# Transformer-style block with bidirectional delta scan, then two convolution-attention layers

A Trainium2 kernel in raw Bass, and a series of changes to it. Each change is traced through the code, then its result is given.

Python calls fill five queues, PE, DVE, ACT, POOL and SP. Each signalled instruction on the first four adds one to its queue's semaphore and returns a mark, the pair of semaphore and count, and `emit` turns the marks handed to an instruction into `wait_ge` calls in front of it. On DVE, ACT and POOL every instruction after the first also waits for its own queue's previous one, while PE and SP rely on explicit marks alone. Weights stream through four RAW slots, are split into a high and a low half in SPL, and `products` multiplies them in three passes into PSUM banks. `tick` advances deferred generators between pieces, and TMP slots and banks carry the marks of their last users to the next one.

## The inputs

The reference program's inputs, by name, type and shape:

~~~text
x: float32 [1, 512, 1024]
c: float32 [1, 1024]
ctx: float32 [1, 256, 1024]
c_ctx: float32 [1024]
norm1_g: float32 [1, 1024]
norm2_g: float32 [1, 1024]
w_mod: float32 [1, 1024, 6144]
b_mod: float32 [1, 6144]
w_in: float32 [1, 1024, 2064]
conv_w: float32 [1, 3, 768]
q_norm_g: float32 [1, 64]
k_norm_g: float32 [1, 64]
a_log: float32 [1, 2, 4]
dt_bias: float32 [1, 2, 4]
o_norm_g: float32 [1, 64]
w_out: float32 [1, 1024, 1024]
w_ff1: float32 [1, 1024, 4096]
w_ff2: float32 [1, 4096, 1024]
p_2: float32 [2, 1, 512, 256]
g_ff1_2: float32 [2, 1024]
w_ff1_in_2: float32 [2, 1024, 5632]
w_ff1_out_2: float32 [2, 2816, 1024]
g_mix_2: float32 [2, 1024]
w_in_2: float32 [2, 1024, 4616]
b_f_2: float32 [2, 8]
w_attn_out_2: float32 [2, 512, 1024]
conv_w_2: float32 [2, 31, 512]
conv_b_2: float32 [2, 512]
g_conv_2: float32 [2, 512]
w_conv_out_2: float32 [2, 512, 1024]
w_out_2: float32 [2, 1024, 1024]
g_ff2_2: float32 [2, 1024]
w_ff2_in_2: float32 [2, 1024, 5632]
w_ff2_out_2: float32 [2, 2816, 1024]
g_ple_2: float32 [2, 1024]
w_ple_gate_2: float32 [2, 1024, 1024]
w_ple_proj_2: float32 [2, 256, 1024]
g_final_2: float32 [1024]
~~~

## The kernel

This version passes the check below. Parts that the changes do not touch are left out, as marked.

~~~python
from contextlib import ExitStack
import numpy as np
import concourse.bass as bass
import concourse.mybir as mybir
F32 = mybir.dt.float32
F32R = mybir.dt.float32r
BF16 = mybir.dt.bfloat16
ALU = mybir.AluOpType
AF = mybir.ActivationFunctionType
AX = mybir.AxisListType.X
KB = 1024
EPS = 1e-6
NEG = -1e30
class Bound:
    def activation(self, *a, **k):
        return lambda eng: eng.activation(*a, **k)
    def dma_start(self, *a, **k):
        return lambda eng: eng.dma_start(*a, **k)
    def matmul(self, *a, **k):
        return lambda eng: eng.matmul(*a, **k)
    def memset(self, *a, **k):
        return lambda eng: eng.memset(*a, **k)
    def reciprocal(self, *a, **k):
        return lambda eng: eng.reciprocal(*a, **k)
    def scalar_tensor_tensor(self, *a, **k):
        return lambda eng: eng.scalar_tensor_tensor(*a, **k)
    def tensor_copy(self, *a, **k):
        return lambda eng: eng.tensor_copy(*a, **k)
    def tensor_reduce(self, *a, **k):
        return lambda eng: eng.tensor_reduce(*a, **k)
    def tensor_scalar(self, *a, **k):
        return lambda eng: eng.tensor_scalar(*a, **k)
    def tensor_tensor(self, *a, **k):
        return lambda eng: eng.tensor_tensor(*a, **k)
    def tensor_tensor_scan(self, *a, **k):
        return lambda eng: eng.tensor_tensor_scan(*a, **k)
    def transpose(self, *a, **k):
        return lambda eng: eng.transpose(*a, **k)
BOUND = Bound()
class Queue:
    def __init__(self, sem, chain):
        self.sem, self.chain, self.n, self.ops = sem, chain, 0, []
    def __call__(self, fn, *marks, sig=True):
        marks = [m for m in marks if m is not None]
        if self.chain and self.n:
            marks.append((self.sem, self.n))
        self.ops.append((marks, fn(BOUND), (self.sem, 1) if sig else None))
        if sig:
            self.n += 1
        return (self.sem, self.n)
    def dma(self, fn, sem, *marks):
        self.ops.append(([m for m in marks if m is not None], fn(BOUND), (sem, 16)))
    def emit(self, eng):
        seen = {}
        for marks, fn, sig in self.ops:
            need = {}
            for s, v in marks:
                if seen.get(id(s), (s, 0))[1] < v:
                    need[id(s)] = (s, max(v, need.get(id(s), (s, 0))[1]))
            for k, (s, v) in need.items():
                eng.wait_ge(s, v)
# ... lines 62 to 65 left out
class Slots:
    def __init__(self, n):
        self.n, self.at, self.free, self.held = n, 0, [[] for _ in range(n)], set()
    def take(self):
        i = next(k % self.n for k in range(self.at, self.at + self.n) if k % self.n not in self.held)
        self.at = i + 1
        self.held.add(i)
        m, self.free[i] = self.free[i], []
        return i, m
    def give(self, i, *marks):
        self.held.discard(i)
        self.free[i] += marks
VCOLS = {}
_at = 0
# ... lines 80 to 84 left out
NV = _at
def build(nc, D, out):
    ctx = ExitStack()
    Z0 = 16512
    def sb(name, shape, dt, kb):
        off = Z0 + int(kb * KB)
        assert off % 32 == 0
        return nc.alloc_sbuf_tensor_at(name, shape, dt, offset=off)
    def sem(name):
        return ctx.enter_context(nc.semaphore(name))
    PE, DVE, ACT, POOL = (Queue(sem(n), n != "s_pe") for n in ("s_pe", "s_dve", "s_act", "s_pool"))
    SP = Queue(None, False)
    PS = ctx.enter_context(nc.psum_tensor("PS", [128, 8, 512], F32))
    XT = sb("XT", [128, 8, 512], F32, 0)
    HS = sb("HS", [128, 8, 2, 512], F32R, 16)
    RAW = sb("RAW", [128, 4, 1024], F32, 48)
    SPL = sb("SPL", [128, 4, 2, 1024], F32R, 64)
    ident = sb("ident", [128, 128], F32, 192)
    ones = sb("ones", [128, 128], F32, 192.5)
    onesbd = sb("onesbd", [128, 128], F32, 193)
    idb = sb("idb", [128, 128], BF16, 193.5)
    causal = sb("causal", [128, 128], BF16, 193.75)
    madd = sb("madd", [128, 2, 128], BF16, 194)
    TMP = sb("TMP", [128, 3, 512], F32, 194.5)
    ACC = sb("ACC", [128, 512], F32, 200.5)
    R = sb("R", [128, 512], F32, 202.5)
    VEC = sb("VEC", [128, NV], F32, 204.5)
    MOD = sb("MOD", [128, 48, 2], F32, 205.875)
    COL = sb("COL", [128, 5, 48], F32, 206.375)
    def vec(name, j=0, n=1):
        a = VCOLS[name][0] + j
        return VEC[:, a:a + n]
    def load(dst, src, name, *marks):
        s = sem(name)
        SP.dma(lambda e: e.dma_start(dst, src), s, *marks)
        return (s, 16)
    banks = [[] for _ in range(8)]
    held_banks = set()
    turn = [0, 0]
    def at_bank(*bs):
        m = []
        for b in bs:
            assert b not in held_banks
            held_banks.add(b)
            m += banks[b]
            banks[b] = []
        return m
    def pair():
        k = next(k for k in range(turn[0], turn[0] + 4)
                 if not {2 * (k % 4), 2 * (k % 4) + 1} & held_banks)
        turn[0] = k + 1
        b = 2 * (k % 4)
        return b, at_bank(b, b + 1)
    def single():
        k = next(k for k in range(turn[1], turn[1] + 8) if k % 8 not in held_banks)
        turn[1] = k + 1
        return k % 8, at_bank(k % 8)
    def free_bank(b, *marks):
        held_banks.discard(b)
        banks[b] += marks
# ... lines 145 to 151 left out
    def issue_load():
        i = len(loaded)
        src, nk, ncol = plan[i]
        s = i % 4
        dst = RAW[:, s, 0:nk * ncol]
        SP.dma(lambda e: e.dma_start(dst, src), ld[s], *raw_free[s])
        loaded.append((ld[s], 16 * (i // 4 + 1)))
# ... lines 159 to 171 left out
    def piece(src):
        i = used[0]
        assert plan[i][0] is src, (i, plan[i][1:])
        used[0] += 1
        while len(parts) < min(i + 4, len(plan)):
            issue_split()
        return i % 4, parts[i]
    def ff(j, n):
        return [(j + a, min(4, n - a)) for a in range(0, n, 4)]
    pieces_of = {}
    on_pool = set()
    def plan_pieces(key, src, nk, k0=0):
        out_ = []
        for a in range(0, nk, 4):
            b = min(4, nk - a)
            p = (src[:, k0 + a:k0 + a + b, :], b, 256)
            if key[0] == "mod" and key[1] >= 8:
                on_pool.add(len(plan))
            plan.append(p)
            out_.append(p)
        pieces_of[key] = out_
    def plan_one(key, src, nk, ncol):
        p = (src, nk, ncol)
        plan.append(p)
        pieces_of[key] = [p]
    W = D
    MODORD = list(range(8, 24))
# ... lines 199 to 215 left out
    def plan_ff(l, w1, w2):
        for a, b in C2:
            for j in range(a, b):
                plan_pieces((w1, l, j), W[w1][l, j], 8)
                plan_pieces((w1, l, 11 + j), W[w1][l, 11 + j], 8)
            for j in range(4):
                plan_pieces((w2, l, a, j), W[w2][l, j], 2 * (b - a), 2 * a)
# ... lines 223 to 240 left out
    PASSES = ((0, 0), (0, 1), (1, 0))
    behind, aside = [], []
    rate = [1]
    soon = []
    def tick(n=1):
        due, soon[:] = soon[:], []
        for fn in due:
            fn()
        for _ in range(n):
            for q in (behind, aside):
                if q and next(q[0], None) is None:
                    q.pop(0)
    def catch_up():
        while behind or aside or soon:
            tick()
    def products(key, uses, ncol=256):
        ps = pieces_of[key]
        done = [[None, None] for _ in uses]
        k0 = 0
        nb = max(1, ncol // 128)
        for pi, p in enumerate(ps):
            slot, (mark, hi, lo) = piece(p[0])
            w = (hi, lo)
            nk = p[1]
            first, final = pi == 0, pi == len(ps) - 1
            for u, (rhs, rmarks, cols, bks, bmarks) in enumerate(uses):
                for b in range(nb):
                    o = PS[0:min(128, ncol), bks[b], cols[0]:cols[1]] if ncol >= 128 else PS[0:ncol, bks[b], cols[0]:cols[1]]
                    for k in range(nk):
                        for x, y in PASSES:
                            st = first and k == 0 and (x, y) == (0, 0)
                            sp = final and k == nk - 1 and (x, y) == (1, 0)
                            l_ = w[x][:, k, b * 128:b * 128 + 128] if ncol >= 128 else w[x][:, k, 0:ncol]
                            r_ = rhs(k0 + k, y)
                            sig = (k == nk - 1 and (x, y) == (1, 0))
                            marks = [mark] if (u == 0 and b == 0 and k == 0 and (x, y) == (0, 0)) else []
                            if b == 0 and (x, y) == (0, 0) and rmarks:
                                marks.append(rmarks[k0 + k])
                            if st:
                                marks += bmarks
                            m = PE(lambda e, o=o, l_=l_, r_=r_, st=st, sp=sp: e.matmul(o, l_, r_, start=st, stop=sp),
                                   *marks, sig=sig)
                    if final:
                        done[u][b] = m
            spl_free[slot] = [m]
            k0 += nk
            tick(rate[0])
        return done
    def hs_rhs(T, n=512, c0=0):
        return lambda k, y: T[:, k, y, c0:c0 + n]
    def dense(key, rhs, rmarks, evac, ncol=256, banks_at=None):
        if banks_at is None:
            b, bm = pair() if ncol == 256 else single()
        else:
            b, bm = banks_at, at_bank(banks_at, banks_at + 1)
        d = products(key, [(rhs, rmarks, (0, 512), (b, b + 1), bm)], ncol)[0]
        for i in range(2 if ncol == 256 else 1):
            r = evac(i, PS[:, b + i, :] if ncol == 256 else PS[0:ncol, b + i, :], d[i])
            if r is not None:
                free_bank(b + i, *r)
        return d[-1] if ncol == 256 else d[0]
    def split_act(T, j, src, mark, wmarks=(), n=512, scale=1.0):
        m = ACT(lambda e: e.activation(T[:, j, 0, 0:n], src, AF.Copy), mark, *wmarks)
        return DVE(lambda e: e.tensor_tensor(T[:, j, 1, 0:n], src, T[:, j, 0, 0:n], ALU.subtract), m)
    def rsqrt_rows(dst, src, mark, scale):
        m = DVE(lambda e: e.tensor_scalar(dst, src, scale, EPS, ALU.mult, ALU.add), mark)
        m = ACT(lambda e: e.activation(dst, dst, AF.Sqrt), m)
        return DVE(lambda e: e.reciprocal(dst, dst), m)
    stat = {"acc": None}
    def stats_add(j, src, mark, acc=ACC, n=512):
        s, fm = tmp.take()
        t = TMP[:, s, 0:n]
        m = ACT(lambda e: e.activation(t, src, AF.Square), mark, *fm)
        if j == 0:
            m = DVE(lambda e: e.tensor_copy(acc[:, 0:n], t), m, stat["acc"])
        else:
            m = DVE(lambda e: e.tensor_tensor(acc[:, 0:n], acc[:, 0:n], t, ALU.add), m)
        tmp.give(s, m)
        return m
    def stats_end(mark, dst=R, acc=ACC, n=512, width=1024):
        b, bm = single()
        o = PS[:, b, 0:n]
        m = PE(lambda e: e.matmul(o, ones[:, :], acc[:, 0:n], start=True, stop=True), mark, *bm)
        stat["acc"] = m
        m = rsqrt_rows(dst[:, 0:n], o, m, 1.0 / width)
        free_bank(b, m)
        return m
    def prep(j, gname, T, mark, wmarks):
        m = ACT(lambda e: e.activation(T[:, j, 0, :], XT[:, j, :], AF.Copy, scale=vec(gname, j)), mark, *wmarks)
        m = DVE(lambda e: e.scalar_tensor_tensor(out=T[:, j, 1, :], in0=XT[:, j, :], scalar=vec(gname, j),
                                                 in1=T[:, j, 0, :], op0=ALU.mult, op1=ALU.subtract), m)
        return m, stats_add(j, XT[:, j, :], mark)
    C4 = sb("C4", [128, 8, 4], F32R, 207.375)
    CSI = sb("CSI", [128, 8, 2], F32, 207.5)
    SEL = sb("SEL", [4, 2], F32, 207.625)
    XC = sb("XC", [128, 8, 256], F32, 112)
    HC = sb("HC", [128, 8, 2, 256], F32R, 96)
# ... lines 338 to 348 left out
    m = ACT(lambda e: e.activation(C4[:, :, 0:2], CSI[:, :, :], AF.Copy), m)
    m_c4 = DVE(lambda e: e.tensor_tensor(C4[:, :, 2:4], CSI[:, :, :], C4[:, :, 0:2], ALU.subtract), m)
    m_sel = DVE(lambda e: e.tensor_tensor(SEL[:, :], ident[0:4, 0:2], ident[0:4, 2:4], ALU.add), m_id)
    mod_mark = {}
    def mod(j):
# ... lines 354 to 356 left out
        for p in pieces_of[("mod", j)]:
            slot, (mark, hi, lo) = piece(p[0])
            for k in range(p[1]):
                for x, w in enumerate((hi, lo)):
                    st, sp = k0 + k == 0 and x == 0, k0 + k == 7 and x == 1
                    done = PE(lambda e: e.matmul(PS[0:4, b, 0:256], C4[:, k0 + k, :], w[:, k, :], start=st, stop=sp),
                              mark, m_c4, *(bm if st else []), sig=(k == p[1] - 1 and x == 1))
            spl_free[slot] = [done]
            k0 += p[1]
            tick(rate[0])
        s, fm = tmp.take()
        row = TMP[0:4, s, 0:256]
        m = DVE(lambda e: e.tensor_copy(row, PS[0:4, b, 0:256]), done, *fm)
        def columns():
            for i in range(2):
                m2 = PE(lambda e: e.matmul(PS[:, b, 2 * i:2 * i + 2], row[:, 128 * i:128 * i + 128], SEL[:, :],
                                           start=True, stop=True), m, m_sel)
            tmp.give(s, m2)
            m3 = DVE(lambda e: e.tensor_tensor(MOD[:, 2 * j:2 * j + 2, :], PS[:, b, 0:4].rearrange("p (a c) -> p a c", c=2),
                                               vec("bmod", 2 * j, 2).unsqueeze(2).to_broadcast([128, 2, 2]), ALU.add), m2, m_vec)
            free_bank(b, m3)
            mod_mark[j] = m3
        soon.append(columns)
    RC = sb("RC", [128, 256], F32, 120)
    ACC2 = sb("ACC2", [128, 256], F32, 121)
    SCG = sb("SCG", [128, 8, 2], F32, 122)
    todo = list(range(16))
    for j in range(8):
        mod(j)
        for i in todo[:3] if j >= 2 else ():
# ... lines 387 to 391 left out
            if i == 7:
                m_r = stats_end(ms)
                stat["acc"] = None
    m_rc = stats_end(msc, RC, ACC2, 256)
    stat["acc"] = None
    catch_up()
    m = DVE(lambda e: e.tensor_scalar(SCG[:, :, :], MOD[:, 8:16, :], 1.0, None, ALU.add), mod_mark[7])
    m_sc = DVE(lambda e: e.tensor_tensor(SCG[:, :, :], SCG[:, :, :],
                                         vec("n1", 0, 8).unsqueeze(2).to_broadcast([128, 8, 2]), ALU.mult), m)
    def modulate(T, rows, rr, n, *marks):
        done, late = [], None
        for j, (x, gain, shift) in enumerate(rows):
# ... lines 404 to 408 left out
            def second(j=j, t=t, shift=shift, m=m, s=s):
                m2 = DVE(lambda e: e.scalar_tensor_tensor(out=T[:, j, 1, 0:n], in0=t, scalar=shift,
                                                          in1=T[:, j, 0, 0:n], op0=ALU.add, op1=ALU.subtract), m)
                tmp.give(s, m2)
                done.append(m2)
# ... lines 414 to 420 left out
    BR = sb("BR", [16, 768], F32, 185)
    TRI = sb("TRI", [128, 2, 128], F32, 184)
# ... lines 423 to 430 left out
    CT = sb("CT", [128, 5, 48], F32, 191)
# ... lines 432 to 434 left out
    G = {}
# ... lines 436 to 481 left out
    XD = sb("XD", [128, 6, 772], F32, 112)
    KBD = sb("KBD", [128, 2, 12, 128], F32, 153)
    QBD = sb("QBD", [128, 2, 8, 128], F32, 165)
    KTK = sb("KTK", [128, 2, 12, 128], F32, 173)
    VST = sb("VST", [128, 2, 12, 64], F32, 185)
    FT = sb("FT", [128, 2, 512], F32, 131)
    AQ = sb("AQ", [128, 4, 512], F32, 135)
    KT = sb("KT", [128, 768], F32, 143)
    VT = sb("VT", [128, 768], F32, 146)
    DZ = sb("DZ", [128, 2, 512], F32, 149)
# ... lines 492 to 498 left out
    def both_dense(j, evac):
        b, bm = pair()
        b2, bm2 = pair()
        d = products(("in", j), [(hs_rhs(HC, 256), hc_marks, (0, 256), (b2, b2 + 1), bm2),
                                 (hs_rhs(HS), hx_marks, (0, 512), (b, b + 1), bm)])
        for i in range(2):
            m1 = evac(i, PS[:, b2 + i, 0:256], d[0][i], True)
            m2 = evac(i, PS[:, b + i, :], d[1][i], False)
            free_bank(b2 + i, m1)
            free_bank(b + i, m2)
    CV = sb("CV", [128, 770], F32, 200.5)
    VB = sb("VB", [128, 12, 128], F32, 112)
    xd_marks = [[None, None] for _ in range(6)]
    cv_free = [hx_marks[-1], m_r, m_rc]
    def evac_xd(blk):
        def ev(i, ps, m, is_ctx):
            o = XD[:, blk + i, 515:771] if is_ctx else XD[:, blk + i, 1:513]
            r = ACT(lambda e: e.activation(o, ps, AF.Copy), m, hx_marks[-1], hc_marks[-1])
            xd_marks[blk + i][0 if is_ctx else 1] = r
            return [r] if False else r
        return ev
# ... lines 520 to 607 left out
    CS = sb("CS", [128, 2, 512], F32, 102)
    RT = sb("RT", [128, 3, 128], F32, 106)
# ... lines 610 to 664 left out
    def evac_kv(i, ps, m, is_ctx):
        T = (KT, VT)[i]
        o = T[:, 512:768] if is_ctx else T[:, 0:512]
        kv_marks.append(ACT(lambda e: e.activation(o, ps, AF.Copy), m))
        return kv_marks[-1]
# ... lines 670 to 679 left out
    def evac_to(T, blk, key):
        def ev(i, ps, m):
            func = AF.Silu if key == "z" else AF.Copy
            r = ACT(lambda e: e.activation(T[:, blk + i, :], ps, func), m)
            out_marks[(key, blk + i)] = r
            if key == "q":
                aside.append(head_norm(T[:, blk + i, :], 512, "qn", 0.125, r, ("q", blk + i)))
            return [r]
        return ev
# ... lines 689 to 694 left out
    PQK = sb("PQK", [128, 2, 2, 8, 128], F32, 16)
    YF = sb("YF", [128, 2, 2, 12, 128], F32, 96)
    OO = sb("OO", [128, 2, 8, 64], F32, 32)
    MSK = sb("MSK", [128, 2, 6, 128], BF16, 128)
    SETS = [[sb(f"st{a}{i}", [128, 4, 128], F32, base + 2 * i) for i in range(4)]
# ... lines 700 to 702 left out
    def bc_col(col, n=128):
        return col.unsqueeze(2).to_broadcast([128, col.shape[1], n])
    def bc_mat(mat, n=4):
        return mat.unsqueeze(1).to_broadcast([128, n, 128])
# ... lines 707 to 709 left out
    def inverse(a, dd, hp, q):
        E_, LT, T_, P_ = SETS[a]
        cs = slice(24 * dd + 12 * hp + 4 * q, 24 * dd + 12 * hp + 4 * q + 4)
        Y = YF[:, dd, hp, 4 * q:4 * q + 4, :]
        flat = lambda t: t.rearrange("p c n -> p (c n)")
        m = DVE(lambda e: e.tensor_tensor(P_[:, :, :], bc_mat(ident[:, :]), bc_col(gc[:, cs]), ALU.mult),
                *phase, *set_free[a])
        set_free[a] = []
        yield 1
        while starting or len(held_banks) > 4:
            yield 1
        starting.append(a)
        b1, bm = single()
        PE(lambda e: e.matmul(PS[:, b1, :], onesbd[:, :], flat(P_[:, :, :]), start=True, stop=False), m, *bm)
        m = PE(lambda e: e.matmul(PS[:, b1, :], idb[:, :], bc_mat(madd[:, dd, :]), start=False, stop=True), *m_bf)
        b3, bm = single()
        for c in range(4):
            k = KBD[:, hp, 4 * q + c, :]
            m3 = PE(lambda e, c=c, k=k: e.matmul(PS[:, b3, 128 * c:128 * c + 128], k, k, start=True, stop=True),
                    bd_marks[("k", hp)], *bm)
        yield 1
        m = DVE(lambda e: e.tensor_tensor(E_[:, :, :], PS[:, b1, :].rearrange("p (c n) -> p c n", n=128),
                                          bc_col(gc[:, cs]), ALU.subtract), m)
        free_bank(b1, m)
        m_e = ACT(lambda e: e.activation(E_[:, :, :], E_[:, :, :], AF.Exp), m)
        m = DVE(lambda e: e.tensor_tensor(P_[:, :, :], bc_mat(ident[:, :]), bc_col(beta[:, cs]), ALU.mult), m, m_beta)
        yield 1
        b2, bm = single()
        m2 = PE(lambda e: e.matmul(PS[:, b2, :], onesbd[:, :], flat(P_[:, :, :]), start=True, stop=True), m, *bm)
        if q < 2:
            b4, bm = single()
            for c in range(4):
                m4 = PE(lambda e, c=c: e.matmul(PS[:, b4, 128 * c:128 * c + 128], KBD[:, hp, 4 * q + c, :],
                                                QBD[:, hp, 4 * q + c, :], start=True, stop=True),
                        bd_marks[("q", hp)], *bm)
        yield 1
        m = DVE(lambda e: e.tensor_tensor(flat(LT[:, :, :]), flat(E_[:, :, :]), PS[:, b3, :], ALU.mult), m_e, m3)
        free_bank(b3, m)
        m = DVE(lambda e: e.tensor_tensor(flat(LT[:, :, :]), flat(LT[:, :, :]), PS[:, b2, :], ALU.mult), m2)
        free_bank(b2, m)
        if q < 2:
            o = PQK[:, dd, hp, 4 * q:4 * q + 4, :]
            mq = DVE(lambda e: e.tensor_tensor(flat(o), flat(E_[:, :, :]), PS[:, b4, :], ALU.mult), m4)
            free_bank(b4, mq)
            pq_marks[(dd, hp, q)] = mq
            m = mq
        starting.pop()
        def level(lv, mark):
            return POOL(lambda e: e.tensor_tensor(E_[:, :, :], LT[:, :, :], bc_mat(MSK[:, dd, lv, :]), ALU.mult), mark)
        m1 = POOL(lambda e: e.tensor_tensor(T_[:, :, :], LT[:, :, :], bc_mat(MSK[:, dd, 0, :]), ALU.mult), m, m_msk)
        my = DVE(lambda e: e.tensor_tensor(Y, bc_mat(ident[:, :]), T_[:, :, :], ALU.subtract), m1)
        ml = level(1, m)
        yield 1
        b1, bm = single()
        for c in range(4):
            m = PE(lambda e, c=c: e.transpose(PS[:, b1, 128 * c:128 * c + 128], Y[:, c, :], ident[:, :]), my, *bm)
        mt = ACT(lambda e: e.activation(flat(T_[:, :, :]), PS[:, b1, :], AF.Copy), m)
        free_bank(b1, mt)
        yield 1
        for lv in range(1, 6):
            b1, bm = single()
            for c in range(4):
                m = PE(lambda e, c=c, b1=b1: e.matmul(PS[:, b1, 128 * c:128 * c + 128], E_[:, c, :], T_[:, c, :],
                                                      start=True, stop=True), ml, mt, *bm)
            if lv < 5:
                ml = level(lv + 1, m)
            mp = ACT(lambda e, b1=b1: e.activation(flat(P_[:, :, :]), PS[:, b1, :], AF.Copy), m)
            free_bank(b1, mp)
            yield 1
            while len(held_banks) > 6:
                yield 1
            b2, bm = single()
            for c in range(4):
                m = PE(lambda e, c=c, b2=b2: e.matmul(PS[:, b2, 128 * c:128 * c + 128], P_[:, c, :], Y[:, c, :],
                                                      start=True, stop=True), mp, my, *bm)
            if lv < 5:
                b3, bm = single()
                for c in range(4):
                    m3 = PE(lambda e, c=c, b3=b3: e.matmul(PS[:, b3, 128 * c:128 * c + 128], Y[:, c, :], P_[:, c, :],
                                                           start=True, stop=True), *bm)
                mt = DVE(lambda e, b3=b3: e.tensor_tensor(flat(T_[:, :, :]), flat(T_[:, :, :]), PS[:, b3, :],
                                                          ALU.subtract), m3)
                free_bank(b3, mt)
                m = m3
            my = DVE(lambda e, b2=b2: e.tensor_tensor(flat(Y), flat(Y), PS[:, b2, :], ALU.subtract), m)
            free_bank(b2, my)
            yield 1
        set_free[a] = [my]
        y_marks[(dd, hp, q)] = my
    def alternate(streams):
        live = [s for s in streams]
        while live:
            live = [s for s in live if next(s, None) is not None]
    def chained(a, jobs):
        for j in jobs:
            yield from inverse(a, *j)
    SC = [[sb(f"sc{i}{k}", [128, 64], F32, 44 + i + 0.25 * k) for k in range(4)] for i in range(4)]
    VN = [sb(f"vn{i}", [128, 64], F32, 202.5 + 0.25 * i) for i in range(4)]
    m_o = DVE(lambda e: e.memset(OO[:, :, :, :], 0.0), *phase)
    o_marks = []
    def scan(i, dd, hp):
        S, VBc, RR, VE = SC[i]
        V2 = VN[i]
        ms = DVE(lambda e: e.memset(S[:, :], 0.0), *phase)
        order = [8, 9, 10, 11] + list(range(8)) if dd == 0 else [11, 10, 9, 8] + list(range(7, -1, -1))
        def beta_v(c, *marks):
            x = 24 * dd + 12 * hp + c
            return POOL(lambda e: e.tensor_scalar(VBc[:, :], VST[:, hp, c, :], beta[:, x:x + 1], None, ALU.mult), *marks)
        mv = beta_v(order[0], m_beta, bd_marks[("v", hp)], *phase)
        yield 1
        for n, c in enumerate(order):
            while (dd, hp, c // 4) not in y_marks:
                yield 1
            x = 24 * dd + 12 * hp + c
            latent = c < 8
            ym = y_marks[(dd, hp, c // 4)]
            b, bm = single()
            mk = PE(lambda e: e.matmul(PS[:, b, 0:64], KBD[:, hp, c, :], S[:, :], start=True, stop=True), ms, *bm)
            if latent:
                mk = PE(lambda e: e.matmul(PS[:, b, 64:128], QBD[:, hp, c, :], S[:, :], start=True, stop=True))
            mr = mfree = DVE(lambda e: e.scalar_tensor_tensor(out=RR[:, :], in0=PS[:, b, 0:64], scalar=bneg[:, x:x + 1],
                                                              in1=VBc[:, :], op0=ALU.mult, op1=ALU.add), mk, mv, m_bneg)
            if latent:
                o = OO[:, hp, c, :]
                mfree = DVE(lambda e: e.scalar_tensor_tensor(out=o, in0=PS[:, b, 64:128], scalar=egc[:, x:x + 1],
                                                             in1=o, op0=ALU.mult, op1=ALU.add), m_o)
            free_bank(b, mfree)
            if n < 11:
                mv = beta_v(order[n + 1], mr)
            yield 1
            b, bm = single()
            m = PE(lambda e: e.matmul(PS[:, b, 0:64], YF[:, dd, hp, c, :], RR[:, :], start=True, stop=True), mr, ym, *bm)
            mve = DVE(lambda e: e.tensor_scalar(VE[:, :], PS[:, b, 0:64], ed[:, x:x + 1], None, ALU.mult), m, m_col)
            if latent:
                mve = DVE(lambda e: e.tensor_copy(V2[:, :], PS[:, b, 0:64]), m)
            free_bank(b, mve)
            yield 1
            b, bm = single()
            m = PE(lambda e: e.matmul(PS[:, b, 0:64], KTK[:, hp, c, :], VE[:, :], start=True, stop=True), mve,
                   bd_marks[("t", hp)], *bm)
            if latent:
                m = PE(lambda e: e.matmul(PS[:, b, 64:128], PQK[:, dd, hp, c, :], V2[:, :], start=True, stop=True))
            ms = mo = DVE(lambda e: e.scalar_tensor_tensor(out=S[:, :], in0=S[:, :], scalar=etot[:, x:x + 1],
                                                           in1=PS[:, b, 0:64], op0=ALU.mult, op1=ALU.add), m)
            if latent:
                mo = DVE(lambda e: e.tensor_tensor(o, o, PS[:, b, 64:128], ALU.add))
                o_marks.append(mo)
            free_bank(b, mo)
            yield 1
    jobs = [(dd, hp, q) for n in range(3) for dd, q in ((0, (2, 0, 1)[n]), (1, (2, 1, 0)[n])) for hp in range(2)]
    alternate([chained(a, jobs[a::3]) for a in range(3)] + [scan(i, i // 2, i % 2) for i in range(4)])
    OD = sb("OD", [128, 2, 8, 2, 64], F32, 16)
    SQ = sb("SQ", [128, 16, 64], F32, 179)
    RO = sb("RO", [128, 16], F32, 183)
    gdn_end = [o_marks[-1], o_marks[-2], o_marks[-3], o_marks[-4]]
    dn_marks = []
    def delta_output():
# ... lines 867 to 876 left out
        for t in range(2):
            m = DVE(lambda e, t=t: e.tensor_tensor(odf[:, :, t, :], of,
                                                   vec("on", 0, 64).unsqueeze(1).to_broadcast([128, 16, 64]), ALU.mult), m)
            yield 1
        for hp in range(2):
            for q in range(2):
                b, bm = single()
                for c in range(4):
                    mm = PE(lambda e, c=c: e.transpose(
                        PS[:, b, 128 * c:128 * c + 128], OD[:, hp, 4 * q + c, :, :].rearrange("p t n -> p (t n)"),
                        ident[:, :]), m, *bm)
                for h in range(2):
                    s_ = slice(64 * h, 64 * h + 64)
                    a = PS[s_, b, :].rearrange("p (c n) -> p c n", n=128)[:, :, 64 * h:64 * h + 64]
                    z = DZ[s_, hp, 256 * q:256 * q + 256].rearrange("p (c n) -> p c n", n=64)
                    mz = DVE(lambda e, a=a, z=z: e.tensor_tensor(z, z, a, ALU.mult), mm)
                free_bank(b, mz)
# ... lines 894 to 897 left out
    PT = sb("PT", [128, 2, 6, 512], F32, 153)
    KD = sb("KD", [128, 2, 768], F32, 96)
    VK = VT[:, :].rearrange("p (t n) -> p t n", n=128)
    PB = sb("PB", [128, 4, 768], F32, 102)
    RT2 = sb("RT2", [128, 3, 128], F32, 177)
    SM = sb("SM", [128, 2, 6], F32, 178.5)
    DFT = sb("DFT", [128, 2, 4, 512], F32, 115)
    DFD = sb("DFD", [128, 256], F32, 185)
    GF = sb("GF", [128, 4, 2, 2, 128], F32, 96)
# ... lines 907 to 930 left out
        def over_sum():
            m2 = DVE(lambda e: e.reciprocal(sm, sm), m)
            p_marks[u] = DVE(lambda e: e.tensor_scalar(p, p, sm, None, ALU.mult), m2)
        scale_rows()
        unscaled.append(over_sum)
    def scale_rows():
        while unscaled:
            unscaled.pop()()
# ... lines 939 to 1022 left out
    def residual(j, ps, m, gain):
        g = gain
        x_marks[j] = DVE(lambda e: e.scalar_tensor_tensor(out=XT[:, j, :], in0=ps, scalar=g, in1=XT[:, j, :],
                                                          op0=ALU.mult, op1=ALU.add), m, x_marks[j])
        return x_marks[j]
    sts = [None]
    def ev_out(jp):
        def ev(i, ps, m):
            j = 2 * jp + i
            r = residual(j, ps, m, MOD[:, 16 + j, 0:1])
            sts[0] = stats_add(j, XT[:, j, :], r)
            return [r]
        return ev
# ... lines 1036 to 1043 left out
    FF = sb("FF", [128, 12, 2, 512], F32R, 96)
    HS2 = sb("HS2", [128, 8, 2, 512], F32R, 160)
    SA = sb("SA", [128, 4, 512], F32, 144)
# ... lines 1047 to 1049 left out
    def part(T, j, src, mark, wmarks):
        return split_act(T, j, src, mark, wmarks)
    def ev_relu(a, jp):
        def ev(i, ps, m):
            s, fm = tmp.take()
            t = TMP[:, s, :]
            m = DVE(lambda e: e.tensor_scalar(t, ps, 0.0, None, ALU.max), m, *fm)
            m2 = ACT(lambda e: e.activation(t, t, AF.Square), m)
            k = 2 * (jp - a) + i
            ff_marks[k] = part(FF, k, t, m2, ff_free)
            tmp.give(s, ff_marks[k])
            return [m]
        return ev
    def ev_ff_out(jp, last, gain, nxt_, T, hfree):
        def ev(i, ps, m):
            j = 2 * jp + i
            r = residual(j, ps, m, gain(j))
            if last:
                nx_marks[j], sts[0] = prep(j, nxt_, T, r, hfree) if nxt_ else (r, stats_add(j, XT[:, j, :], r))
            return [r]
        return ev
# ... lines 1071 to 1079 left out
    AS = sb("AS", [128, 4, 2, 512], F32R, 96)
    CP = sb("CP", [128, 4, 2, 512], F32R, 112)
    MS = sb("MS", [128, 8, 2, 512], F32R, 128)
    QQ = sb("QQ", [128, 4, 512], F32, 128)
    KK = sb("KK", [128, 4, 512], F32, 136)
    VV = sb("VV", [128, 4, 512], F32, 144)
    CA = sb("CA", [128, 4, 512], F32, 152)
    AP_ = sb("AP_", [128, 4, 542], F32, 160)
# ... lines 1088 to 1090 left out
    CW = sb("CW", [128, 132], F32, 191)
    SEL2 = sb("SEL2", [16, 18], F32, 191.625)
    CL = sb("CL", [16, 512], F32, 112)
    RH = sb("RH", [16, 2, 512], F32, 114)
    PTMP = sb("PTMP", [128, 512], F32, 118)
    RCV = sb("RCV", [128, 512], F32, 128)
    MG = sb("MG", [128, 4, 512], F32, 160)
    SM2 = sb("SM2", [128, 2, 6], F32, 191.75)
    PP = sb("PP", [128, 2, 2, 512], F32R, 96)
    PR = sb("PR", [128, 2, 512], F32, 104)
    def times_r(dst, ps, m, scale=None, *marks):
        if scale is None:
            return DVE(lambda e: e.tensor_tensor(dst, ps, R[0:dst.shape[0], :], ALU.mult), m, m_r, *marks)
        return DVE(lambda e: e.scalar_tensor_tensor(out=dst, in0=ps, scalar=scale, in1=R[:, :], op0=ALU.mult,
                                                    op1=ALU.mult), m, m_r, *marks)
    def swiglu(l, w1, w2, T, marks, nxt_, Tn, ff_wait, n_wait):
        nonlocal m_r
# ... lines 1108 to 1110 left out
        for ci, (a, bnd) in enumerate(C2):
            for j in range(a, bnd):
                sa = {}
                def ev_a(i, ps, m, j=j):
                    t = SA[:, 2 * (j % 2) + i, :]
                    m1 = times_r(t, ps, m, None, *sa_free)
                    sa[i] = ACT(lambda e: e.activation(t, t, AF.Silu), m1)
                    return [m1]
                def ev_b(i, ps, m, j=j):
                    s, fm = tmp.take()
                    t = TMP[:, s, :]
                    m1 = times_r(t, ps, m, None, *fm)
                    m2 = DVE(lambda e: e.tensor_tensor(t, t, SA[:, 2 * (j % 2) + i, :], ALU.mult), sa[i])
                    k = 2 * (j - a) + i
                    ff_marks[k] = part(FF, k, t, m2, free)
                    tmp.give(s, ff_marks[k])
                    return [m1]
                dense((w1, l, j), hs_rhs(T), marks, ev_a)
                last_in = dense((w1, l, 11 + j), hs_rhs(T), marks, ev_b)
            for j in range(4):
                last = dense((w2, l, a, j), hs_rhs(FF), list(ff_marks),
                             ev_ff_out(j, ci == 1, lambda q: 0.5, nxt_, Tn, n_wait + [last_in]))
# ... lines 1133 to 1136 left out
    for l in range(2):
# ... lines 1138 to 1142 left out
        m_s2 = load(SEL2[:, :], D["c_sel"], f"s_s2{l}", last)
        m_pd = POOL(lambda e: e.memset(AP_[:, :, 0:30], 0.0), last)
        ap_marks = [None] * 4
        def ev_ga(blk):
            def ev(i, ps, m):
                ap_marks[blk + i] = times_r(AP_[:, blk + i, 30:542], ps, m, None, *z)
                return [ap_marks[blk + i]]
            return ev
        def ev_gb(blk):
            def ev(i, ps, m):
                s, fm = tmp.take()
                t = TMP[:, s, :]
                m1 = times_r(t, ps, m, None, *fm)
                m2 = ACT(lambda e: e.activation(t, t, AF.Sigmoid), m1)
                o = AP_[:, blk + i, 30:542]
                m3 = DVE(lambda e: e.tensor_tensor(o, o, t, ALU.mult), m2, ap_marks[blk + i])
                tmp.give(s, m3)
                ap_marks[blk + i] = m3
                return [m1]
            return ev
        ca_marks = [None] * 4
        def conv31(blk):
            acc = CA[:, blk, :]
            w = lambda k: CW[:, 31 * blk + k:31 * blk + k + 1]
            m = DVE(lambda e: e.tensor_scalar(acc, AP_[:, blk, 0:512], w(0), CW[:, 124 + blk:125 + blk],
                                              ALU.mult, ALU.add), ap_marks[blk], m_pd, m_cw)
            yield 1
            for k in range(1, 31):
                m = DVE(lambda e, k=k: e.scalar_tensor_tensor(out=acc, in0=AP_[:, blk, k:k + 512], scalar=w(k), in1=acc,
                                                              op0=ALU.mult, op1=ALU.add), m)
                ca_marks[blk] = m
                yield 1
        def conv31_pool(blk):
            acc = CA[:, blk, :]
            w = lambda k: CW[:, 31 * blk + k:31 * blk + k + 1]
            m = POOL(lambda e: e.tensor_scalar(acc, AP_[:, blk, 0:512], w(0), CW[:, 124 + blk:125 + blk],
                                               ALU.mult, ALU.add), ap_marks[blk], m_pd, m_cw)
            for k in range(1, 31):
                m = POOL(lambda e, k=k: e.tensor_scalar(PTMP[:, :], AP_[:, blk, k:k + 512], w(k), None, ALU.mult))
                m = POOL(lambda e: e.tensor_tensor(acc, acc, PTMP[:, :], ALU.add))
            ca_marks[blk] = m
        for j in range(2):
            dense(("in2", l, 6 + j), hs_rhs(HS), hx, ev_ga(2 * j))
        for j in range(2):
            dense(("in2", l, 8 + j), hs_rhs(HS), hx, ev_gb(2 * j))
        conv31_pool(3)
        for blk in range(3):
            behind.append(conv31(blk))
        rate[0] = 3
        def ev_f(i, ps, m):
            m1 = times_r(C16[:, :], ps, m, None, *z)
            s, fm = tmp.take()
            t = TMP[0:16, s, :]
            m2 = DVE(lambda e: e.tensor_scalar(C16[:, :], C16[:, :], vec(f"bf_{l}")[0:16, :], None, ALU.add), m1)
            m2 = ACT(lambda e: e.activation(t, C16[:, :], AF.Abs), m2, *fm)
            m2 = ACT(lambda e: e.activation(t, t, AF.Exp, scale=-1.0), m2)
            m2 = ACT(lambda e: e.activation(t, t, AF.Ln, bias=1.0), m2)
            m2 = DVE(lambda e: e.scalar_tensor_tensor(out=t, in0=C16[:, :], scalar=0.0, in1=t, op0=ALU.min,
                                                      op1=ALU.subtract), m2)
            m2 = DVE(lambda e: e.tensor_tensor_scan(C16[:, :], ones[0:16, 0:1].to_broadcast([16, 512]), t, 0.0,
                                                    ALU.mult, ALU.add), m2)
            tmp.give(s, m2)
            c_mark.append(DVE(lambda e: e.tensor_scalar(CL[:, :], C16[:, :], SEL2[:, 0:1], SEL2[:, 1:2],
                                                        ALU.mult, ALU.add), m2, m_s2))
            return [m1]
# ... lines 1208 to 1210 left out
        def ev_qk(T, blk, scale, key):
            def ev(i, ps, m):
                qk_marks[(key, blk + i)] = times_r(T[:, blk + i, :], ps, m, scale, *z)
                return [qk_marks[(key, blk + i)]]
            return ev
        def ev_v(blk):
            def ev(i, ps, m):
# ... lines 1218 to 1220 left out
                def turned():
# ... lines 1222 to 1226 left out
                    o = VV[:, :, 128 * (blk + i):128 * (blk + i) + 128]
                    m3 = ACT(lambda e: e.activation(o, PS[:, b, :].rearrange("p (c n) -> p c n", n=128), AF.Copy),
                             m2, *z)
                    free_bank(b, m3)
# ... lines 1231 to 1324 left out
        def hold(key):
            def ev(i, ps, m):
                held[(key, i)] = (ps, m)
                return None
            return ev
# ... lines 1330 to 1359 left out
        def ev_pg(i, ps, m):
            t = SA[:, i, :]
            m1 = times_r(t, ps, m, None, last)
            held[(2, i)] = ACT(lambda e: e.activation(t, t, AF.Sigmoid), m1)
            return [m1]
# ... lines 1365 to 1392 left out
        def _(eng):
            SP.emit(eng)
            eng.wait_ge(s_out, 16 * 8)
        @block.tensor
        def _(eng):
            PE.emit(eng)
        @block.vector
        def _(eng):
            DVE.emit(eng)
        @block.scalar
        def _(eng):
            ACT.emit(eng)
        @block.gpsimd
        def _(eng):
            POOL.emit(eng)
# ... lines 1408 to 1454 left out
def kernel(**inputs):
# ... lines 1456 to 1459 left out
    def pieces(w):
        k, n = w.shape
        return np.ascontiguousarray(w.reshape(k // 128, 128, n // 256, 256).transpose(2, 1, 0, 3))
    def rows(w):
        return np.ascontiguousarray(w.reshape(w.shape[0] // 128, 128, -1).transpose(1, 0, 2))
    def col(v):
        return v.reshape(-1, 128).T
    w_in = x["w_in"][0]
    two = lambda fn, name: np.stack([fn(x[name][l]) for l in range(2)])
    A = dict(constants())
# ... lines 1470 to 1488 left out
    def gate_cols(v):
        v = v.reshape(2, 2, 2)
        return np.broadcast_to(v.transpose(2, 0, 1)[:, None, :, :, None], (2, 64, 2, 2, 12)).reshape(128, 48)
    V = {"n1": col(x["norm1_g"][0]), "n2": col(x["norm2_g"][0]), "bmod": col(x["b_mod"][0]),
         "cw": x["conv_w"][0].reshape(3, 6, 128).transpose(2, 0, 1).reshape(128, 18),
         "qn": np.tile(x["q_norm_g"][0], 2)[:, None], "kn": np.tile(x["k_norm_g"][0], 2)[:, None], "c": cc,
         "dt": gate_cols(x["dt_bias"][0]), "alog": gate_cols(x["a_log"][0]),
         "on": np.broadcast_to(x["o_norm_g"][0], (128, 64)), "fin": col(x["g_final_2"])}
    for l in range(2):
        V[f"ff1_{l}"], V[f"mix_{l}"] = col(x["g_ff1_2"][l]), col(x["g_mix_2"][l])
        V[f"ff2_{l}"], V[f"ple_{l}"] = col(x["g_ff2_2"][l]), col(x["g_ple_2"][l])
        V[f"bf_{l}"] = np.tile(x["b_f_2"][l], 16)[:, None]
# ... lines 1501 to 1503 left out
    for name, a in A.items():
        a = np.ascontiguousarray(a)
        arrays["in_" + name] = a
        D[name] = nc.dram_tensor("in_" + name, a.shape, mybir.dt.from_np(a.dtype), kind="ExternalInput").ap()
    out = nc.dram_tensor("out_0", (1024, 512), F32, kind="ExternalOutput").ap()
# ... lines 1509 to 1512 left out
~~~

## The check

Each version is built for the chip and then run in the instruction-level simulator with its race detector on. The run must end, and the outputs must be finite and agree with the reference within bounds. A version can fail by a data race (a PSUM bank conflict among them), a semaphore race, a deadlock, NaN or inf, wrong values, a read of memory that it has not written, or a refusal by the build. The simulator fills memory that was never written with NaN and refuses most reads of bytes that still belong to an earlier tile.

## Change 1, to the kernel above

~~~diff
--- before.py
+++ after.py
@@ -42,8 +42,8 @@
         self.sem, self.chain, self.n, self.ops = sem, chain, 0, []
     def __call__(self, fn, *marks, sig=True):
         marks = [m for m in marks if m is not None]
-        if self.chain and self.n:
-            marks.append((self.sem, self.n))
+        if self.chain and self.n >= self.chain:
+            marks.append((self.sem, self.n + 1 - self.chain))
         self.ops.append((marks, fn(BOUND), (self.sem, 1) if sig else None))
         if sig:
             self.n += 1
@@ -92,8 +92,9 @@
         return nc.alloc_sbuf_tensor_at(name, shape, dt, offset=off)
     def sem(name):
         return ctx.enter_context(nc.semaphore(name))
-    PE, DVE, ACT, POOL = (Queue(sem(n), n != "s_pe") for n in ("s_pe", "s_dve", "s_act", "s_pool"))
-    SP = Queue(None, False)
+    PE, DVE, ACT, POOL = (Queue(sem(n), c) for n, c in (("s_pe", 0), ("s_dve", 2), ("s_act", 2),
+                                                          ("s_pool", 1)))
+    SP = Queue(None, 0)
     PS = ctx.enter_context(nc.psum_tensor("PS", [128, 8, 512], F32))
     XT = sb("XT", [128, 8, 512], F32, 0)
     HS = sb("HS", [128, 8, 2, 512], F32R, 16)
@@ -314,8 +315,9 @@
         if j == 0:
             m = DVE(lambda e: e.tensor_copy(acc[:, 0:n], t), m, stat["acc"])
         else:
-            m = DVE(lambda e: e.tensor_tensor(acc[:, 0:n], acc[:, 0:n], t, ALU.add), m)
+            m = DVE(lambda e: e.tensor_tensor(acc[:, 0:n], acc[:, 0:n], t, ALU.add), m, stat["sum"])
         tmp.give(s, m)
+        stat["sum"] = m
         return m
     def stats_end(mark, dst=R, acc=ACC, n=512, width=1024):
         b, bm = single()
@@ -743,9 +745,9 @@
                                                 QBD[:, hp, 4 * q + c, :], start=True, stop=True),
                         bd_marks[("q", hp)], *bm)
         yield 1
-        m = DVE(lambda e: e.tensor_tensor(flat(LT[:, :, :]), flat(E_[:, :, :]), PS[:, b3, :], ALU.mult), m_e, m3)
+        m = m_lt = DVE(lambda e: e.tensor_tensor(flat(LT[:, :, :]), flat(E_[:, :, :]), PS[:, b3, :], ALU.mult), m_e, m3)
         free_bank(b3, m)
-        m = DVE(lambda e: e.tensor_tensor(flat(LT[:, :, :]), flat(LT[:, :, :]), PS[:, b2, :], ALU.mult), m2)
+        m = DVE(lambda e: e.tensor_tensor(flat(LT[:, :, :]), flat(LT[:, :, :]), PS[:, b2, :], ALU.mult), m2, m_lt)
         free_bank(b2, m)
         if q < 2:
             o = PQK[:, dd, hp, 4 * q:4 * q + 4, :]
@@ -791,7 +793,7 @@
                                                           ALU.subtract), m3)
                 free_bank(b3, mt)
                 m = m3
-            my = DVE(lambda e, b2=b2: e.tensor_tensor(flat(Y), flat(Y), PS[:, b2, :], ALU.subtract), m)
+            my = DVE(lambda e, b2=b2: e.tensor_tensor(flat(Y), flat(Y), PS[:, b2, :], ALU.subtract), m, my)
             free_bank(b2, my)
             yield 1
         set_free[a] = [my]
@@ -806,7 +808,7 @@
     SC = [[sb(f"sc{i}{k}", [128, 64], F32, 44 + i + 0.25 * k) for k in range(4)] for i in range(4)]
     VN = [sb(f"vn{i}", [128, 64], F32, 202.5 + 0.25 * i) for i in range(4)]
     m_o = DVE(lambda e: e.memset(OO[:, :, :, :], 0.0), *phase)
-    o_marks = []
+    o_marks, o_last = [], {}
     def scan(i, dd, hp):
         S, VBc, RR, VE = SC[i]
         V2 = VN[i]
@@ -832,7 +834,7 @@
             if latent:
                 o = OO[:, hp, c, :]
                 mfree = DVE(lambda e: e.scalar_tensor_tensor(out=o, in0=PS[:, b, 64:128], scalar=egc[:, x:x + 1],
-                                                             in1=o, op0=ALU.mult, op1=ALU.add), m_o)
+                                                             in1=o, op0=ALU.mult, op1=ALU.add), o_last.get((hp, c), m_o))
             free_bank(b, mfree)
             if n < 11:
                 mv = beta_v(order[n + 1], mr)
@@ -854,6 +856,7 @@
             if latent:
                 mo = DVE(lambda e: e.tensor_tensor(o, o, PS[:, b, 64:128], ALU.add))
                 o_marks.append(mo)
+                o_last[(hp, c)] = mo
             free_bank(b, mo)
             yield 1
     jobs = [(dd, hp, q) for n in range(3) for dd, q in ((0, (2, 0, 1)[n]), (1, (2, 1, 0)[n])) for hp in range(2)]
~~~

The change lets each DVE and ACT instruction wait for all but the latest earlier one on its queue, and adds explicit marks in stats_add, inverse and scan. Two things are to be checked: whether each read of OO in scan is ordered after the last write of the same block, and whether the second multiply in ev_b is ordered after times_r has written the same TMP slot.

In `scan`, the instructions assigned to `mfree` and `mo` read and write `o = OO[:, hp, c, :]`. DVE instruction k now waits for k - 2, so only k - 1 may still be open. Directly before the latent `mfree` stands `mr`, which writes `RR`; directly before `mo` stands `ms`, which writes `S`; no `yield` lies inside either pair. Every earlier write of an OO block is at least two places back and covered. This place holds.

In `ev_b`, `m1 = times_r(t, ps, m, None, *fm)` writes a TMP row as DVE number k. The next DVE call, `e.tensor_tensor(t, t, SA[:, 2 * (j % 2) + i, :], ALU.mult)`, is k + 1 and reads that row. Its chain mark is k + 1 - 2 = k - 1. Its other mark, `sa[i]`, is the ACT Silu queued in `ev_a`, before this `times_r`.

No wait reaches k. By the Trainium skill's VectorE page, consecutive DVE instructions without a semaphore between them can read stale data. The read of TMP races with its write.

Verdict: it fails with a data race.

Result: the version failed with a data race.

~~~text
RaceCondition: Single-core race (core 0)
READ(TMP_59) without proper synchronization with prior op WRITE(TMP_59) which is DVE instruction #1050, but this READ is only synchronized with DVE instructions through #1049.
Prior Instruction I-19278 : DVE TensorTensor wait:S[s_dve]>=1048 out=[dt.float32@TMP_59_set:[[1536, 128], [1, 512]]] in=[dt.float32@PS_set+2048:[[4096, 128], [1, 512]], dt.float32@R_61_set:[[512, 128], [1, 512]]] op=AluOpType.mult  update:S[s_dve]++1
Current Instruction I-19280 : DVE TensorTensor wait:S[s_dve]>=1049 out=[dt.float32@TMP_59_set:[[1536, 128], [1, 512]]] in=[dt.float32@TMP_59_set:[[1536, 128], [1, 512]], dt.float32@SA_141_set:[[2048, 128], [1, 512]]] op=AluOpType.mult  update:S[s_dve]++1
~~~

## Change 2, to the kernel above

~~~diff
--- before.py
+++ after.py
@@ -42,8 +42,8 @@
         self.sem, self.chain, self.n, self.ops = sem, chain, 0, []
     def __call__(self, fn, *marks, sig=True):
         marks = [m for m in marks if m is not None]
-        if self.chain and self.n:
-            marks.append((self.sem, self.n))
+        if self.chain and self.n > 1:
+            marks.append((self.sem, self.n - 1))
         self.ops.append((marks, fn(BOUND), (self.sem, 1) if sig else None))
         if sig:
             self.n += 1
~~~

The change makes every chained queue, DVE, ACT and POOL, wait for the instruction before the previous one rather than for the previous one. Two things are to be checked: whether the add in conv31_pool is ordered after the POOL write of PTMP that it reads, and whether the second multiply into LT in inverse is ordered after the first.

In `conv31_pool` the multiply into `PTMP` is followed by `e.tensor_tensor(acc, acc, PTMP[:, :], ALU.add)` without marks, so no wait covers that write. Both span 128 partitions, and by the Trainium skill's GPSIMD page each core keeps its own sixteen and starts the next instruction after its share. This place does not decide.

In `inverse` the two multiplies into LT are DVE neighbours. The second has the chain mark of the instruction before the first, and `m2`, a PE mark queued earlier. That is a fault.

A third place is met sooner, in the opening phase whose sum `stats_end(ms)` closes at `i == 7`. `stats_add` queues one DVE instruction per call. For j == 0 `tensor_copy` writes `acc` as number k; where no left-out line queues other DVE work between, the next call's add is k + 1 and reads `acc`. It waits for k - 1 and for the ACT Square, which waits for its source and its slot's earlier user. Nothing waits for k, so the read of ACC races with its write, long before LT is used.

Verdict: it fails with a data race.

Result: the version failed with a data race.

~~~text
RaceCondition: Single-core race (core 0)
READ(ACC_60) without proper synchronization with prior op WRITE(ACC_60) which is DVE instruction #17, but this READ is only synchronized with DVE instructions through #16.
Prior Instruction I-16612 : DVE TensorCopy wait:S[s_dve]>=15 out=[dt.float32@ACC_60_set:[[512, 128], [1, 512]]] in=[dt.float32@TMP_59_set:[[1536, 128], [1, 512]]]  update:S[s_dve]++1
Current Instruction I-16615 : DVE TensorTensor wait:S[s_dve]>=16 out=[dt.float32@ACC_60_set:[[512, 128], [1, 512]]] in=[dt.float32@ACC_60_set:[[512, 128], [1, 512]], dt.float32@TMP_59_set+512:[[1536, 128], [1, 512]]] op=AluOpType.add  update:S[s_dve]++1
~~~

## Change 3, to the kernel above

This one passes the check and is taken as given; a later change starts from it.

~~~diff
--- before.py
+++ after.py
@@ -42,8 +42,8 @@
         self.sem, self.chain, self.n, self.ops = sem, chain, 0, []
     def __call__(self, fn, *marks, sig=True):
         marks = [m for m in marks if m is not None]
-        if self.chain and self.n:
-            marks.append((self.sem, self.n))
+        if self.chain and self.n >= self.chain:
+            marks.append((self.sem, self.n + 1 - self.chain))
         self.ops.append((marks, fn(BOUND), (self.sem, 1) if sig else None))
         if sig:
             self.n += 1
@@ -743,9 +743,9 @@
                                                 QBD[:, hp, 4 * q + c, :], start=True, stop=True),
                         bd_marks[("q", hp)], *bm)
         yield 1
-        m = DVE(lambda e: e.tensor_tensor(flat(LT[:, :, :]), flat(E_[:, :, :]), PS[:, b3, :], ALU.mult), m_e, m3)
+        m = m_lt = DVE(lambda e: e.tensor_tensor(flat(LT[:, :, :]), flat(E_[:, :, :]), PS[:, b3, :], ALU.mult), m_e, m3)
         free_bank(b3, m)
-        m = DVE(lambda e: e.tensor_tensor(flat(LT[:, :, :]), flat(LT[:, :, :]), PS[:, b2, :], ALU.mult), m2)
+        m = DVE(lambda e: e.tensor_tensor(flat(LT[:, :, :]), flat(LT[:, :, :]), PS[:, b2, :], ALU.mult), m2, m_lt)
         free_bank(b2, m)
         if q < 2:
             o = PQK[:, dd, hp, 4 * q:4 * q + 4, :]
@@ -1120,7 +1120,7 @@
                     s, fm = tmp.take()
                     t = TMP[:, s, :]
                     m1 = times_r(t, ps, m, None, *fm)
-                    m2 = DVE(lambda e: e.tensor_tensor(t, t, SA[:, 2 * (j % 2) + i, :], ALU.mult), sa[i])
+                    m2 = DVE(lambda e: e.tensor_tensor(t, t, SA[:, 2 * (j % 2) + i, :], ALU.mult), sa[i], m1)
                     k = 2 * (j - a) + i
                     ff_marks[k] = part(FF, k, t, m2, free)
                     tmp.give(s, ff_marks[k])
~~~

## Change 4, on top of change 3

This one passes the check and is taken as given; later changes start from it.

~~~diff
--- before.py
+++ after.py
@@ -92,8 +92,9 @@
         return nc.alloc_sbuf_tensor_at(name, shape, dt, offset=off)
     def sem(name):
         return ctx.enter_context(nc.semaphore(name))
-    PE, DVE, ACT, POOL = (Queue(sem(n), n != "s_pe") for n in ("s_pe", "s_dve", "s_act", "s_pool"))
-    SP = Queue(None, False)
+    PE, DVE, ACT, POOL = (Queue(sem(n), c) for n, c in (("s_pe", 0), ("s_dve", 2), ("s_act", 2),
+                                                          ("s_pool", 1)))
+    SP = Queue(None, 0)
     PS = ctx.enter_context(nc.psum_tensor("PS", [128, 8, 512], F32))
     XT = sb("XT", [128, 8, 512], F32, 0)
     HS = sb("HS", [128, 8, 2, 512], F32R, 16)
@@ -314,8 +315,9 @@
         if j == 0:
             m = DVE(lambda e: e.tensor_copy(acc[:, 0:n], t), m, stat["acc"])
         else:
-            m = DVE(lambda e: e.tensor_tensor(acc[:, 0:n], acc[:, 0:n], t, ALU.add), m)
+            m = DVE(lambda e: e.tensor_tensor(acc[:, 0:n], acc[:, 0:n], t, ALU.add), m, stat["sum"])
         tmp.give(s, m)
+        stat["sum"] = m
         return m
     def stats_end(mark, dst=R, acc=ACC, n=512, width=1024):
         b, bm = single()
@@ -791,7 +793,7 @@
                                                           ALU.subtract), m3)
                 free_bank(b3, mt)
                 m = m3
-            my = DVE(lambda e, b2=b2: e.tensor_tensor(flat(Y), flat(Y), PS[:, b2, :], ALU.subtract), m)
+            my = DVE(lambda e, b2=b2: e.tensor_tensor(flat(Y), flat(Y), PS[:, b2, :], ALU.subtract), m, my)
             free_bank(b2, my)
             yield 1
         set_free[a] = [my]
@@ -806,7 +808,7 @@
     SC = [[sb(f"sc{i}{k}", [128, 64], F32, 44 + i + 0.25 * k) for k in range(4)] for i in range(4)]
     VN = [sb(f"vn{i}", [128, 64], F32, 202.5 + 0.25 * i) for i in range(4)]
     m_o = DVE(lambda e: e.memset(OO[:, :, :, :], 0.0), *phase)
-    o_marks = []
+    o_marks, o_last = [], {}
     def scan(i, dd, hp):
         S, VBc, RR, VE = SC[i]
         V2 = VN[i]
@@ -832,7 +834,7 @@
             if latent:
                 o = OO[:, hp, c, :]
                 mfree = DVE(lambda e: e.scalar_tensor_tensor(out=o, in0=PS[:, b, 64:128], scalar=egc[:, x:x + 1],
-                                                             in1=o, op0=ALU.mult, op1=ALU.add), m_o)
+                                                             in1=o, op0=ALU.mult, op1=ALU.add), o_last.get((hp, c), m_o))
             free_bank(b, mfree)
             if n < 11:
                 mv = beta_v(order[n + 1], mr)
@@ -854,6 +856,7 @@
             if latent:
                 mo = DVE(lambda e: e.tensor_tensor(o, o, PS[:, b, 64:128], ALU.add))
                 o_marks.append(mo)
+                o_last[(hp, c)] = mo
             free_bank(b, mo)
             yield 1
     jobs = [(dd, hp, q) for n in range(3) for dd, q in ((0, (2, 0, 1)[n]), (1, (2, 1, 0)[n])) for hp in range(2)]
~~~

## Change 5, on top of change 4

~~~diff
--- before.py
+++ after.py
@@ -92,9 +92,8 @@
         return nc.alloc_sbuf_tensor_at(name, shape, dt, offset=off)
     def sem(name):
         return ctx.enter_context(nc.semaphore(name))
-    PE, DVE, ACT, POOL = (Queue(sem(n), c) for n, c in (("s_pe", 0), ("s_dve", 2), ("s_act", 2),
-                                                          ("s_pool", 1)))
-    SP = Queue(None, 0)
+    PE, DVE, ACT, POOL = (Queue(sem(n), n != "s_pe") for n in ("s_pe", "s_dve", "s_act", "s_pool"))
+    SP = Queue(None, False)
     PS = ctx.enter_context(nc.psum_tensor("PS", [128, 8, 512], F32))
     XT = sb("XT", [128, 8, 512], F32, 0)
     HS = sb("HS", [128, 8, 2, 512], F32R, 16)
~~~

The change passes booleans as chain again, for all five queues, and leaves the threshold formula and the explicit marks as they are. Two things are to be checked: whether self.n + 1 - self.chain with chain True makes each DVE, ACT and POOL instruction wait for its direct predecessor, and whether PE and SP, with chain False, still take every ordering they need from explicit marks.

With chain True, which counts as 1, the test reads n >= 1 and the threshold is n + 1 - 1 = n. Instruction k of DVE, ACT or POOL is queued with n = k - 1 and waits for k - 1. The explicit marks `stat["sum"]`, `m_lt`, `my`, `m1` and `o_last` name counts no larger than n on s_dve. `emit` takes the maximum, so they change no wait and ask for nothing that lies ahead.

PE and SP get False where the version it starts from passes 0. Both are false, so neither queue gains or loses a wait. On PE, `products` gives a piece's first matmul `mark`, each k its entry of `rmarks`, and the starting matmul `bmarks`. In `scan` the first matmul carries `ms` and `*bm`; the unmarked one on QBD stands behind those waits, and behind the `bd_marks[("q", hp)]` wait that `inverse` placed on PE before its `y_marks` entry existed. SP's transfers go through `dma`, which never reads chain; `issue_load` passes `*raw_free[s]` for the RAW slot it overwrites.

Verdict: it passes the check.

Result: the version passed the check.

## Change 6, on top of change 4

~~~diff
--- before.py
+++ after.py
@@ -745,9 +745,9 @@
                                                 QBD[:, hp, 4 * q + c, :], start=True, stop=True),
                         bd_marks[("q", hp)], *bm)
         yield 1
-        m = m_lt = DVE(lambda e: e.tensor_tensor(flat(LT[:, :, :]), flat(E_[:, :, :]), PS[:, b3, :], ALU.mult), m_e, m3)
+        m = DVE(lambda e: e.tensor_tensor(flat(LT[:, :, :]), flat(E_[:, :, :]), PS[:, b3, :], ALU.mult), m_e, m3)
         free_bank(b3, m)
-        m = DVE(lambda e: e.tensor_tensor(flat(LT[:, :, :]), flat(LT[:, :, :]), PS[:, b2, :], ALU.mult), m2, m_lt)
+        m = DVE(lambda e: e.tensor_tensor(flat(LT[:, :, :]), flat(LT[:, :, :]), PS[:, b2, :], ALU.mult), m2)
         free_bank(b2, m)
         if q < 2:
             o = PQK[:, dd, hp, 4 * q:4 * q + 4, :]
~~~

The change removes the name m_lt in inverse and the mark that the second multiply into LT took from the first. Two things are to be checked: whether the second multiply into LT is ordered after the first has written LT, and whether the mark handed to level and to the POOL multiply into T_ covers the last write of LT.

In `inverse` the first multiply writes LT from `E_` and bank b3; call it DVE number k. Only `free_bank(b3, m)` follows, which queues nothing, and no `yield` intervenes. The second multiply, `e.tensor_tensor(flat(LT[:, :, :]), flat(LT[:, :, :]), PS[:, b2, :], ALU.mult)`, is therefore k + 1 and reads LT. DVE has chain 2, so its own wait is k + 1 - 2 = k - 1. Its mark `m2` is the PE product of `onesbd` with `P_`, queued before the first multiply; it waited for the DVE write of `P_`, also older than k. No wait on any path reaches k, so the read of LT is unordered against the write.

The mark `m` for `level` and for the POOL multiply into `T_` is the second multiply's count, or that of `mq`, which is queued after it. A wait for either count covers k and k + 1. That hand-over is ordered.

The break lies between the two DVE multiplies: the second can take LT before the first has written it, which is a data race.

Verdict: it fails with a data race.

Result: the version failed with a data race.

~~~text
RaceCondition: Single-core race (core 0)
READ(st01_97) without proper synchronization with prior op WRITE(st01_97) which is DVE instruction #256, but this READ is only synchronized with DVE instructions through #255.
Prior Instruction I-17210 : DVE TensorTensor wait:S[s_pe]>=254 out=[dt.float32@st01_97_set:[[512, 128], [1, 512]]] in=[dt.float32@st00_96_set:[[512, 128], [1, 512]], dt.float32@PS_set+2048:[[4096, 128], [1, 512]]] op=AluOpType.mult  update:S[s_dve]++1
Current Instruction I-17213 : DVE TensorTensor wait:S[s_dve]>=255 out=[dt.float32@st01_97_set:[[512, 128], [1, 512]]] in=[dt.float32@st01_97_set:[[512, 128], [1, 512]], dt.float32@PS_set+2560:[[4096, 128], [1, 512]]] op=AluOpType.mult  update:S[s_dve]++1
~~~
